# A change to a kernel

A Trainium2 kernel in Tile. Each change is traced through the code before it is run; then its result is given, and at the end why.

## The reference

~~~python
import math
import jax, jax.numpy as jnp
from jax import lax
import numpy as np
D_MODEL = 1024
BATCH = 1
SEQ = 256
DEPTH = 1
DEC_BATCH = 1
DEC_SEQ = 2048
PAST_LEN = 512
GRID_W = 64
N_HEADS = 4
HEAD_DIM = 64
V_DIM = 2 * HEAD_DIM
ATTN_WIDTH = N_HEADS * V_DIM
QK_WIDTH = N_HEADS * 2 * HEAD_DIM
N_FOUR_GROUPS = 4
FOUR_GROUP = 128
FOUR_WIDTH = N_FOUR_GROUPS * FOUR_GROUP
PROJ_WIDTH = 2 * QK_WIDTH + ATTN_WIDTH + FOUR_WIDTH
MIX_WIDTH = ATTN_WIDTH + FOUR_WIDTH
D_FF = 4 * D_MODEL
ROPE_BASE = 10000.0
ROPE_AXIS_DIM = HEAD_DIM // 2
Q_BLOCK = 128
EPS = 1e-6
kernel_name = "hybrid_diffattn_fnet_prefix_dit_step"
def rms_norm(x, g):
    xf = x.astype(jnp.float32)
    y = xf * lax.rsqrt(jnp.mean(xf * xf, axis=-1, keepdims=True) + EPS)
    return (y * g.astype(jnp.float32)).astype(x.dtype)
def adaln(cvec, w_mod, b_mod):
    m = jax.nn.silu(cvec) @ w_mod + b_mod
    return jnp.split(m[:, None, :], 6, axis=-1)
def rope_tables(n):
    rows = n // GRID_W
    row = jnp.broadcast_to(jnp.arange(rows)[:, None], (rows, GRID_W)).reshape(n).astype(jnp.float32)
    col = jnp.broadcast_to(jnp.arange(GRID_W)[None, :], (rows, GRID_W)).reshape(n).astype(jnp.float32)
    inv = ROPE_BASE ** (-jnp.arange(0, ROPE_AXIS_DIM, 2, dtype=jnp.float32) / ROPE_AXIS_DIM)
    ang_r = (row[:, None] * inv)[:, None, None, :]
    ang_c = (col[:, None] * inv)[:, None, None, :]
    return jnp.cos(ang_r), jnp.sin(ang_r), jnp.cos(ang_c), jnp.sin(ang_c)
def rotate_half_pairs(x, cos, sin):
    x1, x2 = jnp.split(x, 2, axis=-1)
    cos = cos.astype(x.dtype)
    sin = sin.astype(x.dtype)
    return jnp.concatenate([x1 * cos - x2 * sin, x2 * cos + x1 * sin], axis=-1)
def apply_axial_rope(x, tables):
    cos_r, sin_r, cos_c, sin_c = tables
    xr, xc = jnp.split(x, 2, axis=-1)
    return jnp.concatenate([rotate_half_pairs(xr, cos_r, sin_r), rotate_half_pairs(xc, cos_c, sin_c)], axis=-1)
def project(h, w_in, q_g, k_g):
    b, n, _ = h.shape
    p = h @ w_in
    q, k, v, f = jnp.split(p, [QK_WIDTH, 2 * QK_WIDTH, 2 * QK_WIDTH + ATTN_WIDTH], axis=-1)
    q = rms_norm(q.reshape(b, n, N_HEADS, 2, HEAD_DIM), q_g)
    k = rms_norm(k.reshape(b, n, N_HEADS, 2, HEAD_DIM), k_g)
    v = v.reshape(b, n, N_HEADS, V_DIM)
    f = f.reshape(b, n, N_FOUR_GROUPS, FOUR_GROUP)
    return q, k, v, f
def diff_lambda(lq1, lk1, lq2, lk2, lam_init):
    l1 = jnp.exp(jnp.sum(lq1.astype(jnp.float32) * lk1.astype(jnp.float32)))
    l2 = jnp.exp(jnp.sum(lq2.astype(jnp.float32) * lk2.astype(jnp.float32)))
    return l1 - l2 + lam_init
def diff_attention(q, k, v, lam):
    b, nq, h, _, dh = q.shape
    nblk = nq // Q_BLOCK
    scale = 1.0 / math.sqrt(dh)
    qb = q.reshape(b, nblk, Q_BLOCK, h, 2, dh).transpose(1, 0, 2, 3, 4, 5)
    def one_block(qblk):
        s = jnp.einsum('bqhmd,bkhmd->bhmqk', qblk, k).astype(jnp.float32) * scale
        p = jax.nn.softmax(s, axis=-1)
        a = p[:, :, 0] - lam * p[:, :, 1]
        return jnp.einsum('bhqk,bkhe->bqhe', a.astype(v.dtype), v)
    o = lax.map(one_block, qb)
    return o.transpose(1, 0, 2, 3, 4).reshape(b, nq, h, V_DIM)
def fourier_mix(f, w_four):
    b, n, _, _ = f.shape
    spec = jnp.fft.fft2(f.astype(jnp.float32), axes=(1, 3), norm='ortho').real.astype(f.dtype)
    return jnp.einsum('bngc,gce->bnge', spec, w_four).reshape(b, n, FOUR_WIDTH)
def merge(attn, four, subln_g, lam_init, w_out):
    b, n = attn.shape[:2]
    a = rms_norm(attn, subln_g) * (1.0 - lam_init)
    return jnp.concatenate([a.reshape(b, n, ATTN_WIDTH), four], axis=-1) @ w_out
def sq_relu_mlp(h, w1, w2):
    return jnp.square(jax.nn.relu(h @ w1)) @ w2
def setup_inputs(seed: int = 0) -> dict:
    key = jax.random.key(seed)
    ks = jax.random.split(key, 24)
    f32 = jnp.float32
    nrm = lambda k, shape, s: (jax.random.normal(k, shape, f32) * s)
    return {
        'x_prompt': nrm(ks[0], (BATCH, SEQ, D_MODEL), 1.0),
        'x_sample': nrm(ks[1], (DEC_BATCH, DEC_SEQ, D_MODEL), 1.0),
        'c': nrm(ks[2], (DEC_BATCH, D_MODEL), 1.0),
        'cache_k': nrm(ks[3], (DEC_BATCH, DEPTH, PAST_LEN, N_HEADS, 2, HEAD_DIM), 1.0),
        'cache_v': nrm(ks[4], (DEC_BATCH, DEPTH, PAST_LEN, N_HEADS, V_DIM), 1.0),
        'c_ctx': nrm(ks[5], (D_MODEL,), 1.0),
        'w_mod': nrm(ks[6], (DEPTH, D_MODEL, 6 * D_MODEL), 0.5 * D_MODEL ** -0.5),
        'b_mod': nrm(ks[7], (DEPTH, 6 * D_MODEL), 0.02),
        'norm1_g': 1.0 + nrm(ks[8], (DEPTH, D_MODEL), 0.02),
        'w_in': nrm(ks[9], (DEPTH, D_MODEL, PROJ_WIDTH), D_MODEL ** -0.5),
        'q_norm_g': 1.0 + nrm(ks[10], (DEPTH, HEAD_DIM), 0.02),
        'k_norm_g': 1.0 + nrm(ks[11], (DEPTH, HEAD_DIM), 0.02),
        'lambda_q1': nrm(ks[12], (DEPTH, HEAD_DIM), 0.1),
        'lambda_k1': nrm(ks[13], (DEPTH, HEAD_DIM), 0.1),
        'lambda_q2': nrm(ks[14], (DEPTH, HEAD_DIM), 0.1),
        'lambda_k2': nrm(ks[15], (DEPTH, HEAD_DIM), 0.1),
        'subln_g': 1.0 + nrm(ks[16], (DEPTH, V_DIM), 0.02),
        'w_four': nrm(ks[17], (DEPTH, N_FOUR_GROUPS, FOUR_GROUP, FOUR_GROUP), FOUR_GROUP ** -0.5),
        'w_out': nrm(ks[18], (DEPTH, MIX_WIDTH, D_MODEL), MIX_WIDTH ** -0.5),
        'norm2_g': 1.0 + nrm(ks[19], (DEPTH, D_MODEL), 0.02),
        'w1': nrm(ks[20], (DEPTH, D_MODEL, D_FF), D_MODEL ** -0.5),
        'w2': nrm(ks[21], (DEPTH, D_FF, D_MODEL), D_FF ** -0.5),
    }
def reference(x_prompt, x_sample, c, cache_k, cache_v, c_ctx, w_mod, b_mod, norm1_g, w_in,
              q_norm_g, k_norm_g, lambda_q1, lambda_k1, lambda_q2, lambda_k2, subln_g,
              w_four, w_out, norm2_g, w1, w2):
    xp = x_prompt
    xs = x_sample
    tables = rope_tables(xs.shape[1])
    new_k, new_v = [], []
    for l in range(DEPTH):
        lam_init = 0.8 - 0.6 * math.exp(-0.3 * l)
        lam = diff_lambda(lambda_q1[l], lambda_k1[l], lambda_q2[l], lambda_k2[l], lam_init)
        sh1, sc1, g1, sh2, sc2, g2 = adaln(c_ctx[None, :], w_mod[l], b_mod[l])
        h = rms_norm(xp, norm1_g[l]) * (1 + sc1) + sh1
        q, k, v, f = project(h, w_in[l], q_norm_g[l], k_norm_g[l])
        attn = diff_attention(q, k, v, lam)
        mix = merge(attn, fourier_mix(f, w_four[l]), subln_g[l], lam_init, w_out[l])
        xp = xp + g1 * mix
        h = rms_norm(xp, norm2_g[l]) * (1 + sc2) + sh2
        xp = xp + g2 * sq_relu_mlp(h, w1[l], w2[l])
        new_k.append(k)
        new_v.append(v)
        sh1, sc1, g1, sh2, sc2, g2 = adaln(c, w_mod[l], b_mod[l])
        h = rms_norm(xs, norm1_g[l]) * (1 + sc1) + sh1
        q, k, v, f = project(h, w_in[l], q_norm_g[l], k_norm_g[l])
        q = apply_axial_rope(q, tables)
        k = apply_axial_rope(k, tables)
        k_all = jnp.concatenate([cache_k[:, l].astype(k.dtype), k], axis=1)
        v_all = jnp.concatenate([cache_v[:, l].astype(v.dtype), v], axis=1)
        attn = diff_attention(q, k_all, v_all, lam)
        mix = merge(attn, fourier_mix(f, w_four[l]), subln_g[l], lam_init, w_out[l])
        xs = xs + g1 * mix
        h = rms_norm(xs, norm2_g[l]) * (1 + sc2) + sh2
        xs = xs + g2 * sq_relu_mlp(h, w1[l], w2[l])
    new_cache_k = jnp.stack(new_k, axis=1)
    new_cache_v = jnp.stack(new_v, axis=1)
    return (xp, xs, new_cache_k, new_cache_v)
_drawn_inputs = setup_inputs
def setup_inputs(seed=0):
    import zlib
    import numpy as np
    out = dict(_drawn_inputs(seed))
    spreads = {}
    factors = {'cache_k': 4.783,
     'cache_v': 4.024,
     'norm1_g': 3.117,
     'q_norm_g': 8.0,
     'k_norm_g': 2.759,
     'lambda_q1': 8.0,
     'lambda_k1': 3.667,
     'lambda_q2': 64.0,
     'lambda_k2': 8.0,
     'subln_g': 23.943,
     'norm2_g': 6.17}
    for name, (base, spread) in spreads.items():
        noise = np.random.default_rng([zlib.crc32(name.encode()), seed]).standard_normal(out[name].shape)
        drawn = base * np.exp(spread * noise) if base else spread * noise
        out[name] = __import__('jax').numpy.asarray(drawn.astype(out[name].dtype))
    for name, factor in factors.items():
        out[name] = (out[name] * factor).astype(out[name].dtype)
    return out
~~~

## The kernel

This version passes the check below. Parts that the changes do not touch are left out, as marked.

~~~python
import math
from contextlib import ExitStack
import numpy as np
import concourse.bass as bass
import concourse.tile as tile
from concourse import mybir
from concourse.masks import make_identity
F32 = mybir.dt.float32
F32R = mybir.dt.float32r
AF = mybir.ActivationFunctionType
ALU = mybir.AluOpType
AX = mybir.AxisListType
# ... lines 13 to 16 left out
KD = D // P
# ... lines 18 to 31 left out
def body(tc, a, out):
    nc = tc.nc
    ctx = ExitStack()
    with ctx:
# ... lines 36 to 66 left out
        nlam = cst("nlam", [P, 1])
# ... lines 68 to 98 left out
        def setup_gains(pool, lq):
# ... lines 100 to 107 left out
            nc.vector.tensor_reduce(ls, lq[:, 0:2, :], axis=AX.X, op=ALU.add)
            nc.scalar.activation(ls, ls, AF.Exp)
            nc.vector.tensor_sub(nlam, ls[:, 1:2], ls[:, 0:1])
            nc.vector.tensor_scalar_add(nlam, nlam, -LAM_INIT)
# ... lines 112 to 130 left out
        def mod_group_v(t2, pps, gi, w):
            pm = pps.tile([P, 4, 2], F32, tag="pm", name=f"pm{gi}")
            for s in range(2):
                acc = t2(f"macc{gi}_{s}")
                for k in range(KD):
# ... lines 136 to 138 left out
                    else:
                        nc.vector.scalar_tensor_tensor(acc, wk, sc, acc, op0=ALU.mult, op1=ALU.add)
# ... lines 141 to 153 left out
        def norm(pool, xt, nm, dst=None):
# ... lines 155 to 157 left out
            nc.vector.tensor_scalar(ss, ss, 1.0 / D, EPS, op0=ALU.mult, op1=ALU.add)
# ... lines 159 to 174 left out
        with ExitStack() as c1:
# ... lines 176 to 203 left out
            def squares(i, m, single=False):
# ... lines 205 to 209 left out
                nc.vector.tensor_reduce(ss[:, m * 8:m * 8 + 8], sq.rearrange("p (g d) -> p g d", d=64), axis=AX.X, op=ALU.add)
                c = slice(m * 8, m * 8 + 8) if single else slice(0, 16)
                if m == 1 or single:
                    nc.vector.tensor_scalar(ss[:, c], ss[:, c], 1.0 / 64, EPS, op0=ALU.mult, op1=ALU.add)
# ... lines 214 to 344 left out
            with tc.manual_schedule():
                with tc.tile_pool(name="p0r", bufs=3) as rows, tc.tile_pool(name="p0m", bufs=KD - 3, side="right") as more:
# ... lines 347 to 360 left out
                    for k in range(KD):
                        for gi in range(3):
                            nc.tensor.matmul(pr[gi][0:2, :], cols[:, k:k + 9:8], wm[k][:, gi * 512:gi * 512 + 512], start=(k == 0), stop=(k == KD - 1))
                        for s in range(2):
# ... lines 365 to 367 left out
                            else:
                                nc.vector.scalar_tensor_tensor(acc[s], wk, sc, acc[s], op0=ALU.mult, op1=ALU.add)
# ... lines 370 to 375 left out
                with tc.tile_pool(name="p0h", bufs=6, reuse_waits="tile") as halves:
# ... lines 377 to 399 left out
                    def h_mod(dst, pt, k, eng):
                        sc, sh = scale1[:, k, 1:2], modc[:, k, 1:2]
                        if eng is nc.vector:
                            nc.vector.tensor_scalar(dst, pt[:, k % 4, :], sc, sh, op0=ALU.mult, op1=ALU.add)
# ... lines 404 to 557 left out
        with ExitStack() as c2:
# ... lines 559 to 641 left out
            with tc.manual_schedule():
# ... lines 643 to 651 left out
                nc.gpsimd.tensor_scalar(kn[:, 0:1], ident[:, 0:1], -1.0, 0.0, op0=ALU.mult, op1=ALU.add)
# ... lines 653 to 658 left out
                def group_parts(h):
# ... lines 660 to 664 left out
                    nc.gpsimd.tensor_scalar(r[:, :, 2, :], f32(r[:, :, 1, :]), -1.0, 0.0, op0=ALU.mult, op1=ALU.add)
                    nc.gpsimd.tensor_scalar(l[:, :, 2, :], f32(l[:, :, 1, :]), -1.0, 0.0, op0=ALU.mult, op1=ALU.add)
# ... lines 667 to 722 left out
        with ExitStack() as c3_:
# ... lines 724 to 756 left out
            class Group:
# ... lines 758 to 810 left out
                def combine(self, j):
                    nk, tot = self.hd.nk, self.tot[j]
                    nc.vector.tensor_reduce(tot[:, 0:2], self.sm[j][:, :, 0:self.hd.nbk], axis=AX.X, op=ALU.add)
                    nc.vector.reciprocal(tot[:, 2:3], tot[:, 1:2])
                    (nc.vector if j and self.vcomb else nc.gpsimd).tensor_scalar(tot[:, 3:4], tot[:, 0:1], tot[:, 2:3], nlam, op0=ALU.mult, op1=ALU.mult)
                    nc.gpsimd.tensor_scalar(self.s0e[:, j:j + 1], tot[:, 0:1], tot[:, 0:1], EPS, op0=ALU.mult, op1=ALU.mult)
                    if j and self.vcomb:
                        return
                    for x in range(2):
# ... lines 820 to 824 left out
                        nc.gpsimd.tensor_scalar(p, p, tot[:, 3:4], 0.0, op0=ALU.mult, op1=ALU.add)
                        nc.gpsimd.tensor_add(d, d, p)
                def piece(self, b):
                    x = int(b * 512 >= PCUT)
                    d = self.p0[1][:, b * 512:b * 512 + 512]
                    nc.vector.scalar_tensor_tensor(d, self.p1[1, x][:, b * 512 - x * PCUT:b * 512 - x * PCUT + 512],
                                                   self.tot[1][:, 3:4], d, op0=ALU.mult, op1=ALU.add)
# ... lines 832 to 879 left out
                def o5(self):
                    nc.vector.scalar_tensor_tensor(self.oss[:, 0:2], self.oss[:, 0:2], 1.0 / P, self.s0e, op0=ALU.mult, op1=ALU.add)
                    pow_mhalf(self.oss[:, 2:4], self.oss[:, 0:2], 2)
                def o6(self):
                    for j in range(2):
                        c = slice(j * P, j * P + P)
                        nc.gpsimd.tensor_scalar(self.o[:, c], self.o[:, c], self.oss[:, 2 + j:3 + j], 0.0, op0=ALU.mult, op1=ALU.add)
                        (nc.gpsimd if self.end else nc.sync).dma_start(att[self.hd.tok0 + self.g * 2 + j][:, self.hd.hc], self.o[:, c])
            ev, GR = [], []
            def add(t, fn, *args):
# ... lines 890 to 908 left out
            for h in range(H):
                hd = Head(0, h)
                base = h * 32 * T
                add(base - 18 * T + 0.7 if h else -3.04 * T, hd.load_k)
                add(base - 14 * T + 0.7 if h else 0.9 * T, hd.load_v)
                for g in range(hd.ng):
                    gr = Group(hd, g)
                    GR.append(gr)
                    add(base - 3 * T if base else -3.03 * T, gr.qload)
                    for st in range(4):
                        j, m = divmod(st, 2)
                        t0 = base + st * T
                        for b in range(hd.nbk):
                            add(t0 + (SC["f"][m][b] - 1) * T, gr.fill, j, m, b)
                            add(t0 + (SC["r"][m][b] - 1) * T, gr.rowmax, j, m, b)
                            add(t0 + SC["e"][m][b] * T, gr.exp, j, m, b)
                        add(t0 + (CB[m] - 1) * T, gr.comb, j, m)
                        if m:
                            add(t0 + CC * T, gr.combine, j)
                    for n, kb in enumerate(range(0, hd.nkt, 2)):
                        w = base + (AVS + (0, 0, 1, 1, 1, 2, 2, 3, 3, 3)[n]) * T
                        add(w + PV["tr"][n] * T, gr.tr, kb)
                        add(w + PV["ah"][n] * T, gr.ah, kb)
                        if kb not in FULL:
                            add(w + PV["al"][n] * T, gr.al, kb)
                        add(w + PV["mu"][n] * T, gr.mul, kb)
                    w = base + (AVS + 5) * T
                    for n, fn in enumerate((gr.o1, gr.o2, gr.o3, gr.o4, gr.o5, gr.o6)):
                        if gr.last and n > 2:
                            LASTO.append(fn)
                        else:
                            add(w + (OT[1] + 0.05 if gr.last and n == 2 else OT[n]) * T, fn)
                    base += 4 * T
            add(base - 16 * T, load_wout)
# ... lines 943 to 1024 left out
        LEFT = {1: "a11", 2: "a12", 3: "s4", 4: "a22", 5: "s1", 6: "s2", 7: "s3"}
# ... lines 1026 to 1052 left out
        def w_ahead():
# ... lines 1054 to 1056 left out
            nc.vector.tensor_add(R["s1"], R["a21"], R["a22"])
            nc.vector.tensor_sub(R["s2"], R["s1"], R["a11"])
# ... lines 1059 to 1076 left out
        NTH = NT // P // 2
        seq = [i + s * NTH for i in (2, 3, 4, 5, 0, 1, 6, 7, 8) for s in range(2)]
        LAST = seq[-1]
        fss = cst("fss", [P, 4])
        with ExitStack() as c4, ExitStack() as c4x, ExitStack() as c4w:
# ... lines 1082 to 1093 left out
            def w_split(hf, k0=0, k1=KD):
                c = slice(hf * 512, hf * 512 + 512)
                wh, wl = WO[hf]
                for k in range(k0, k1):
                    nc.scalar.copy(wh[k], WOUT[k][:, c])
                    nc.vector.tensor_sub(wl[k], WOUT[k][:, c], f32(wh[k]))
            def x_load(i):
                src = a["x_prompt"][0][i * P:i * P + P] if i < 2 else a["x_sample"][0][i * P - NP:i * P - NP + P]
                if i == LAST:
                    XT[i] = [f32(ms2s.tile([P, 2, 384], F32R, tag="sh", name=f"xo{i}_{hf}", bufs=2)).rearrange("p a b -> p (a b)")[:, 0:512]
                             for hf in range(2)]
                    for hf in range(2):
                        nc.sync.dma_start(XT[i][hf], src[:, hf * 512:hf * 512 + 512])
                else:
                    XT[i] = tx.tile([P, D], F32, tag="x", name=f"xo{i}", bufs=3)
                    nc.sync.dma_start(XT[i], src)
            def mix_load(i):
                mT = tx.tile([P, 8, P], F32, tag="mT", name=f"mT{i}")
                nc.sync.dma_start(mT[:, 4:8, :], four[:, i * P:i * P + P].rearrange("(k p) t -> p k t", p=P))
                am = tx.tile([P, 512], F32, tag="am", name=f"am{i}")
                nc.sync.dma_start(am, att[i])
                M[i] = am, mT
            def mix(i, rest=False):
                am, mT = M[i]
                pm = pp.tile([P, 4, P], F32, tag="pm", name=f"pmx{i}", bufs=1)
                for k in range(4):
                    nc.tensor.transpose(pm[:, k, :], am[:, k * P:k * P + P], ident)
                nc.scalar.activation(mT[:, 0:4, :], pm, AF.Copy, scale=cols[:, 96:97])
                if rest:
                    m_split(i, 0)
                    return
                mh = tm.tile([P, KD, P], F32R, tag="mh", name=f"mh{i}")
                ml = tm.tile([P, KD, P], F32R, tag="ml", name=f"ml{i}")
                nc.vector.tensor_copy(mh, mT)
                nc.vector.tensor_sub(ml, mT, f32(mh))
                M[i] = mh, ml
            def m_split(i, k):
                mT = M[i][1]
                if i not in MS:
                    MS[i] = [tm.tile([P, KD, P], F32R, tag=f"m{x}", name=f"m{x}{i}") for x in "hl"]
                mh, ml = MS[i]
                nc.vector.tensor_copy(mh[:, k:k + 4, :], mT[:, k:k + 4, :])
                nc.vector.tensor_sub(ml[:, k:k + 4, :], mT[:, k:k + 4, :], f32(mh[:, k:k + 4, :]))
            def x_half(i, hf):
                return XT[i][hf] if i == LAST else XT[i][:, hf * 512:hf * 512 + 512]
            def out_mm(i, hf, ks=range(KD), first=True, last=True):
                mh, ml = MS.get(i) or M[i]
                if first:
                    PS[i, hf] = pp.tile([P, 512], F32, tag="po", name=f"po4_{i}_{hf}", bufs=3)
                po = PS[i, hf]
                wh, wl = WO[hf]
                for n, k in enumerate(ks):
                    mm3(po, mh[:, k, :], ml[:, k, :], wh[k], wl[k], first and not n, last and n == len(ks) - 1)
            def out_post(i, hf):
                s = 1 if i < 2 else 0
                gt = t4.tile([P, 512], F32, tag="gt", name=f"gt{i}_{hf}")
                nc.vector.tensor_mul(gt, PS.pop((i, hf)), g1[s][:, hf * 512:hf * 512 + 512])
                nc.vector.tensor_add(x_half(i, hf), x_half(i, hf), gt)
            def x_store(i):
                if i == LAST:
                    for hf in range(2):
                        nc.sync.dma_start(xnew[i][:, hf * 512:hf * 512 + 512], XT[i][hf])
                else:
                    nc.sync.dma_start(xnew[i], XT[i])
            def x_norm(i):
                XN[i] = tg.tile([P, D], F32, tag="xn", name=f"xn{i}")
                norm(t4, XT[i], f"b{i}", XN[i])
            def finish(i):
                s = 1 if i < 2 else 0
                HT[i] = mod_T(t4, pp, XN.pop(i), scale2, 24, s, f"b{i}", bufs=4)
                t = i % NTH
                b, c = t // 3, slice(t % 3 * P, t % 3 * P + P)
                if i < NTH:
                    if t == NTH - 1:
                        for p, k in ((1, 0), (2, 4)):
                            nc.sync.dma_start(hop[p][b][:, :, c], HT[i][:, k:k + 4, :])
                    return
                ha, hb = HT.pop(t), HT.pop(i)
                b11, b21, b12, b22 = ha[:, 0:4, :], ha[:, 4:8, :], hb[:, 0:4, :], hb[:, 4:8, :]
                T = [t4.tile([P, 4, P], F32, tag="ht", name=f"ht{n}_{t}", bufs=6) for n in range(4)]
                nc.gpsimd.tensor_sub(T[0], b12, b11)
                nc.gpsimd.tensor_sub(T[1], b22, T[0])
                nc.gpsimd.tensor_sub(T[2], b22, b12)
                nc.gpsimd.tensor_sub(T[3], T[1], b21)
                for p, src in ((1, b11), (6, T[1]), (2, b21), (7, T[2]), (5, T[0]), (4, T[3]), (3, b22)):
                    nc.sync.dma_start(hop[p][b][:, :, c], src)
            class Prompt:
                def __init__(self, h):
                    self.h, self.nm, self.p, self.S = h, f"p{h}", [None] * 2, [None] * 2
                def load(self):
                    h, nm = self.h, self.nm
                    kv = ms1.tile([P, 1536], F32R, tag="hr", name=f"kv{nm}", bufs=3)
                    self.K = [kv[:, m * 256:m * 256 + 256] for m in range(2)]
                    self.V = kv[:, 512:1024].rearrange("p (t x e) -> p t x e", t=2, x=2)
                    self.Q = [ms1.tile([P, 2, 256], F32R, tag="raw", name=f"q{nm}_{x}", bufs=8) for x in range(2)]
                    self.t = t4.tile([P, 26], F32, tag="pst", name=f"st{nm}")
                    for x in range(2):
                        nc.sync.dma_start(f32(self.Q[x]), qd[1][h, 0][:, x])
                    for m in range(2):
                        nc.sync.dma_start(f32(self.K[m]), kd[1][h, m])
                    nc.sync.dma_start(f32(self.V), vd[1][h])
                def bank(self, j):
                    return pp.tile([P, 512], F32, tag=("pr", "pg")[j], name=f"S{self.nm}_{j}", bufs=1)
                def scores(self):
                    for j in range(2):
                        S = self.S[j] = self.S[j] or self.bank(j)
                        for m in range(2):
                            for x in range(2):
                                nc.tensor.matmul(S[:, m * 256:m * 256 + 256], self.Q[x][:, m, j * P:j * P + P], self.K[m],
                                                 start=(x == 0), stop=(x == 1))
                def weights(self):
                    for j in range(2):
                        t = self.t[:, j * 10:j * 10 + 10]
                        S, p = self.S[j], ms2s.tile([P, 768], F32, tag="sl", name=f"pp{self.nm}_{j}", bufs=2)
                        self.p[j] = p
                        nc.vector.tensor_reduce(t[:, 0:2], S.rearrange("p (m k) -> p m k", m=2), axis=AX.X, op=ALU.max, negate=True)
                        for m in range(2):
# ... lines 1211 to 1224 stand in the diff
                    nc.scalar.copy(self.A[0], pt)
                    nc.vector.tensor_sub(self.A[1], pt, f32(self.A[0]))
                def mul(self):
                    po = pp.tile([P, 512], F32, tag="po", name=f"po{self.nm}", bufs=3)
                    for t in range(2):
                        c = slice(t * 256, t * 256 + 256)
                        mm3(po[:, 0:256], self.V[:, t, 0, :], self.V[:, t, 1, :], self.A[0][:, c], self.A[1][:, c], not t, bool(t))
                    self.o = ms2s.tile([P, 768], F32, tag="sh", name=f"o{self.nm}", bufs=2)
                    nc.scalar.copy(self.o[:, 0:256], po[:, 0:256])
                def out(self):
                    po, o, t = pp.tile([P, 512], F32, tag="pg", name=f"oo{self.nm}", bufs=1), self.o[:, 256:512], self.t
                    for j in range(2):
                        nc.tensor.transpose(po[:, j * P:j * P + P], self.o[:, j * P:j * P + P], ident)
                    nc.vector.tensor_copy(o, po[:, 0:256])
                    for j in range(2):
                        nc.scalar.activation(self.o[:, 512:512 + P], o[:, j * P:j * P + P], AF.Square, accum_out=t[:, 22 + j:23 + j])
                    nc.vector.scalar_tensor_tensor(t[:, 22:24], t[:, 22:24], 1.0 / P, t[:, 20:22], op0=ALU.mult, op1=ALU.add)
                    pow_mhalf(t[:, 24:26], t[:, 22:24], 2)
                    for j in range(2):
                        nc.gpsimd.tensor_scalar(o[:, j * P:j * P + P], o[:, j * P:j * P + P], t[:, 24 + j:25 + j], 0.0, op0=ALU.mult, op1=ALU.add)
                        nc.sync.dma_start(att[j][:, self.h * P:self.h * P + P], o[:, j * P:j * P + P])
            def prompt(slot):
                for h, gp in enumerate(PR):
                    k = slot - 2 - 2 * h
                    if k == 3:
                        gp.out()
                    elif k == 2:
                        gp.mul()
                    elif k == 1:
                        gp.tr()
                        if h < H - 2:
                            PR[h + 2].load()
                    elif k == 0:
                        gp.scores()
                        gp.weights()
            with tc.manual_schedule():
                N4 = len(seq)
                s0, s1, s2 = seq[:3]
                mix_load(s0)
                mix_load(s1)
                x_load(s0)
# ... lines 1266 to 1282 stand in the diff
                ms1 = ctx.enter_context(tc.tile_pool(name="m_s1", bufs=2, side="right"))
                ms2s = ctx.enter_context(tc.tile_pool(name="m_s2s", bufs=2, side="right", reuse_waits="tile"))
                mix_load(s2)
                x_load(s2)
                for h in range(2):
                    PR[h].load()
                out_mm(s1, 1)
                prompt(0)
                out_post(s0, 1)
                out_mm(s0, 0)
                prompt(1)
                mk_gate(pp, g1[0], 16, 0, (0,))
                out_post(s1, 1)
                mix(s2)
                out_post(s0, 0)
                x_store(s0)
                x_norm(s0)
                mix_load(seq[3])
                x_load(seq[3])
                out_mm(s1, 0)
                prompt(2)
                out_post(s1, 0)
                x_store(s1)
                x_norm(s1)
# ... lines 1307 to 1313 stand in the diff
                        mix(seq[n + 1])
                    if n < N4 - 2:
                        mix_load(seq[n + 2])
                        x_load(seq[n + 2])
                    if n == N4 - 1:
                        c4w.close()
                        c4x.close()
                        ms2 = ctx.enter_context(tc.tile_pool(name="m_s2", bufs=2, side="right", reuse_waits="tile"))
                        c5r = ExitStack()
                        hpa = c5r.enter_context(tc.tile_pool(name="m_ha", bufs=1, side="right", reuse_waits="tile"))
                    out_post(i, 0)
# ... lines 1325 to 1332 stand in the diff
                    if n == N4 - 1:
                        mlp_ahead(2)
# ... lines 1335 to 1340 stand in the diff
                        h_load(0, ORDER[n - N4 + 6])
                    if n == N4 - 3:
                        w_ahead()
                        w_load(1)
        with c5r, ExitStack() as c5:
            hp.update((p, c5.enter_context(tc.tile_pool(name=f"m_h{p}", bufs=1, reuse_waits="tile"))) for p in (3, 4, 5, 2, 7))
            t5 = c5.enter_context(tc.tile_pool(name="m_t", bufs=2, reuse_waits="tile"))
            pp = c5.enter_context(tc.tile_pool(name="m_p", bufs=2, space=PSUM, reuse_waits="tile"))
            PSB, U, G = {}, {}, {}
            def w_add(q, n):
                R = RAW[q]
                x, y, f = (("a21", "a22", nc.vector.tensor_add), ("s1", "a11", nc.vector.tensor_sub),
                           ("a11", "a21", nc.vector.tensor_sub), ("a12", "s2", nc.vector.tensor_sub))[n]
                t = t5.tile([P, 512], F32, tag=f"ws{n}", name=f"ws{n}_{q}", bufs=1)
                f(t, R[x], R[y])
                R[f"s{n + 1}"] = t
            TS = {}
            def ts_load(k):
                TS[k] = ms1.tile([P, 4, 384], F32, tag="hr", name=f"ts{k}", bufs=3).rearrange("p a b -> p (a b)").rearrange("p (n c) -> p n c", n=3)
                nc.sync.dma_start(TS[k][:, 0:2, :], w2s[:, 0, k, :].rearrange("p (n c) -> p n c", n=2))
                nc.sync.dma_start(TS[k][:, 2, :], w2s[:, 1, k, 512:1024])
            def ts_sum(k):
                b = [TS[k][:, n, :] for n in range(3)]
                nc.vector.tensor_sub(b[0], b[1], b[0])
                nc.vector.tensor_sub(b[1], b[2], b[1])
                nc.vector.tensor_sub(b[2], b[2], b[0])
            def mms(q, p):
                b = q // NF
                bank = {1: "A", 2: "A", 6: "B", 7: "B", 5: "C", 3: "C", 4: "D"}[p]
                first = p in (1, 6, 5, 4)
                if first:
                    PSB[q, bank] = pp.tile([P, 384], F32, tag=f"p{bank}", name=f"p{bank}{q}")
                ps = PSB[q, bank]
                (wh, wl), (hh, hl) = WO5[wset(q), p], HO[b, p]
                for k in range(4):
                    c = slice(k * P, k * P + P)
                    nc.tensor.matmul(ps, wh[:, c], hh[:, k, :], start=first and k == 0, stop=False, skip_group_check=True)
                    nc.tensor.matmul(ps, wh[:, c], hl[:, k, :], start=False, stop=False, skip_group_check=True)
                    nc.tensor.matmul(ps, wl[:, c], hh[:, k, :], start=False, stop=k == 3, skip_group_check=True)
                return ps
            SQ = []
            def squares():
                for q, nm, z in SQ:
                    g = t5.tile([P, 384], F32, tag=f"g{nm}", name=f"g{nm}_{q}")
                    nc.scalar.activation(g, z, AF.Relu)
                    nc.scalar.activation(g, g, AF.Square)
                    G[q, nm] = g
                SQ.clear()
            def post(q, p, ps):
                def new(nm):
                    U[q, nm] = t5.tile([P, 384], F32, tag=f"u{nm}", name=f"u{nm}_{q}")
                    return U[q, nm]
                if p == 1:
                    nc.scalar.copy(new("s"), ps)
                elif p == 6:
                    nc.vector.tensor_add(new("2"), ps, U[q, "s"])
                elif p == 2:
                    SQ.append((q, "11", ps))
                elif p == 7:
                    nc.vector.tensor_add(new("3"), ps, U[q, "s"])
                else:
                    z = new("z")
                    if p == 4:
                        nc.vector.tensor_sub(z, U[q, "3"], ps)
                    else:
                        nc.vector.tensor_add(z, ps, U[q, "3" if p == 5 else "2"])
                    SQ.append((q, {5: "22", 4: "21", 3: "12"}[p], z))
            def g_add(q, n):
                g11, g12, g21, g22 = (G[q, x] for x in ("11", "12", "21", "22"))
                t = t5.tile([P, 384], F32, tag="gs", name=f"gs{n}_{q}", bufs=4)
                if n == 0:
                    nc.gpsimd.tensor_add(t, g12, g22)
                elif n == 1:
                    nc.gpsimd.tensor_sub(t, G[q, 0], g11)
                elif n == 2:
                    nc.gpsimd.tensor_sub(t, g11, g12)
                else:
                    nc.gpsimd.tensor_sub(t, g21, G[q, 1])
                G[q, n] = t
            def g_stores(q, n):
# ... lines 1421 to 1426 left out
            def fin_norm():
# ... lines 1428 to 1432 left out
                nc.vector.tensor_scalar(fss[:, 2:3], fss[:, 2:3], 1.0 / D, EPS, op0=ALU.mult, op1=ALU.add)
# ... lines 1434 to 1542 left out
        with ExitStack() as c6:
# ... lines 1544 to 1550 left out
            def x_load(i, b):
                for j in range(3):
                    tg = target(PO[i], 3 * b + j)
                    if tg:
                        X[j] = t6.tile([P, 512], F32, tag="x", name=f"x{i}_{b}_{j}", bufs=4)
                        nc.sync.dma_start(X[j], xnew[tg[0]][:, tg[1] * 512:tg[1] * 512 + 512])
# ... lines 1557 to 1597 left out
            with tc.manual_schedule():
                pend, NM, loaded, KS = None, 7 * 24, 4, []
                for i in range(7):
                    for b in range(3):
                        ps = [pp.tile([P, 512], F32, tag="ps", name=f"ps{i}_{b}_{j}", bufs=6) for j in range(3)]
                        for k in range(16):
# ... lines 1604 to 1618 left out
                            if k == 12 and (i, b) != (6, 2):
                                x_load(i, b)
                            if (i, b, k) == (6, 2, 6):
                                x_load(i, b)
# ... lines 1623 to 1703 left out
~~~

## The check

Each version is built for the chip and then run in the instruction-level simulator with its race detector on. The run must end, and the outputs must be finite and agree with the reference within bounds. A version can fail by a data race, a semaphore race, a deadlock, NaN or inf, wrong values, a read of memory that it has not written, or a refusal by the build. The simulator fills memory that was never written with NaN and refuses most reads of bytes that still belong to an earlier tile. Tile gives a tile its slot at its first write; tiles of one tag take their slots in the order in which the code first writes them, while other ready work may be reordered; a deadlock over slots is found when the kernel is built. The race detector takes semaphore waits and drains, with what follows from them, as order. Queue order serves between TensorE's matmuls and transposes, except in the row-tile case below; on another engine it does not order a compute instruction's write after an earlier compute instruction's read, whatever the distance. It also counts as data races, when nothing orders them, two engines on one PSUM bank and 32-partition quadrant, reads included; two matmuls from different row tiles of one tiling mode into one bank and quadrant; and two Pool instructions in which different Q7 cores both read or both write the same 16 partitions, the cores being counted from each operand's start partition. A wait on an engine's compute instruction covers its earlier compute instructions. Most reads of SBUF or PSUM bytes last written under another tensor's name are refused, padding included.

## Change 1, to the kernel above

~~~diff
--- before.py
+++ after.py
@@ -1211,14 +1211,13 @@
                             nc.scalar.activation(p[:, m * 256:m * 256 + 256], S[:, m * 256:m * 256 + 256], AF.Exp, bias=t[:, m:m + 1],
                                                  accum_out=t[:, 2 + m:3 + m])
                         nc.vector.reciprocal(t[:, 4:5], t[:, 3:4])
-                        nc.gpsimd.tensor_scalar(t[:, 5:6], t[:, 2:3], t[:, 4:5], nlam, op0=ALU.mult, op1=ALU.mult)
+                        nc.vector.tensor_scalar(t[:, 5:6], t[:, 2:3], t[:, 4:5], nlam, op0=ALU.mult, op1=ALU.mult)
+                        nc.vector.scalar_tensor_tensor(p[:, 0:256], p[:, 256:512], t[:, 5:6], p[:, 0:256], op0=ALU.mult, op1=ALU.add)
                         nc.gpsimd.tensor_scalar(self.t[:, 20 + j:21 + j], t[:, 2:3], t[:, 2:3], EPS, op0=ALU.mult, op1=ALU.mult)
-                        nc.gpsimd.tensor_scalar(p[:, 256:512], p[:, 256:512], t[:, 5:6], 0.0, op0=ALU.mult, op1=ALU.add)
-                        nc.gpsimd.tensor_add(p[:, 0:256], p[:, 0:256], p[:, 256:512])
                 def tr(self):
                     pt = pp.tile([P, 512], F32, tag="pr", name=f"pt{self.nm}", bufs=1)
-                    for t in range(2):
-                        for j in range(2):
+                    for j in range(2):
+                        for t in range(2):
                             c = (t * 2 + j) * P
                             nc.tensor.transpose(pt[:, c:c + P], self.p[j][:, t * P:t * P + P], ident)
                     self.A = [ms1.tile([P, 512], F32R, tag="raw", name=f"a{x}{self.nm}", bufs=8) for x in "hl"]
@@ -1266,17 +1265,17 @@
                 x_load(s1)
                 PR = [Prompt(h) for h in range(H)]
                 PR[0].S[0] = PR[0].bank(0)
+                w_split(1, 4, 7)
                 m_split(s0, 4)
-                w_split(1, 4, 6)
                 out_mm(s0, 1, (4, 5), True, False)
-                w_split(1, 6, 8)
+                w_split(1, 7, 8)
                 mix(s0, True)
                 out_mm(s0, 1, (6, 7), False, False)
                 w_split(1, 0, 4)
                 out_mm(s0, 1, range(4), False, True)
+                mix(s1)
                 for fn in LASTO:
                     fn()
-                mix(s1)
                 mk_gate(pp, g1[0], 16, 0, (1,))
                 w_split(0)
                 kv_even.close()
@@ -1307,7 +1306,6 @@
                 finish(s0)
                 for n, i in enumerate(seq[2:], 2):
                     out_mm(i, 0)
-                    prompt(2 * n - 1)
                     if n == 7:
                         mk_gate(pp, g1[1], 16, 1)
                     if n < N4 - 1:
@@ -1325,8 +1323,8 @@
                     if n == N4 - 1:
                         mlp_ahead(0)
                     finish(seq[n - 1])
+                    prompt(2 * n - 1)
                     out_mm(i, 1)
-                    prompt(2 * n)
                     if n == N4 - 1:
                         mlp_ahead(1)
                     out_post(i, 1)
@@ -1335,6 +1333,7 @@
                     x_store(i)
                     if n < N4 - 1:
                         x_norm(i)
+                    prompt(2 * n)
                     if n == N4 - 7:
                         w_load(0)
                     if n in (N4 - 6, N4 - 5, N4 - 4):
~~~

### Trace

1. The hunks, in order.
 - `weights`: `t[:, 5:6]` moves from Pool to Vector. The Pool multiply and add on `p` become one Vector `scalar_tensor_tensor` into `p[:, 0:256]`, and the Pool write of `self.t[:, 20 + j:21 + j]` now follows it.
 - `tr`: the loops over `t` and `j` swap around the four transposes into `pt` (PSUM tag "pr").
 - Prologue: `w_split(1, 4, 7)` comes before `m_split(s0, 4)`, then `w_split(1, 7, 8)`. `mix(s1)` moves ahead of the `LASTO` calls. Tags touched include "pm", "mh" and "ml".
 - Main loop: `prompt(2 * n - 1)` moves from just after `out_mm(i, 0)` to after `finish(seq[n - 1])`.
 - Main loop: `prompt(2 * n)` moves from just after `out_mm(i, 1)` to after `x_norm(i)`. Tags include "pr", "pg", "po", "raw", "hr", "pst", "sl" and "sh"; the DRAM buffers `att[0]` and `att[1]` are touched too.

2. `weights` arithmetic. Before, `t5 = t2 * t4 * nlam`, then `p1 = p1 * t5 + 0`, then `p0 = p0 + p1`. After, the Vector line gives `p0 = p1 * t5 + p0` with the same `t5`. `nlam` is `exp(l2) - exp(l1) - LAM_INIT`, so the sign is kept. Does anything printed later need the scaled `p[:, 256:512]`? `tr` reads `self.p[j][:, t * P:t * P + P]` with `t` in 0 and 1, which is columns 0 to 255 only. That closes it.

3. Legality of the new Vector operands. Two pointer scalars in one instruction must share a dtype, as the Trainium skill's page on DVE scalar operands says; `t` and `nlam` are both F32 `[P, 1]`. All operands lie in SBUF and start at partition 0, so the two SBUF tensor inputs share a quadrant. The output of `scalar_tensor_tensor` exactly equals one input, and `piece` has that form already. `t[:, 5:6]` written on Vector and read by the next Vector instruction is a dependency on a tile, for which Tile emits the wait. Closed.

4. `tr` order. `c = (t * 2 + j) * P` gives 0, 256, 128, 384 in the new order, against 0, 128, 256, 384 before. The four blocks are disjoint, each is a whole transpose, and none accumulates. The consumer reads all of `pt` afterwards. The order is free.

5. Weight splits for `s0`. `out_mm(s0, 1, (4, 5), True, False)` reads `wh[4]`, `wh[5]`, and columns 4 and 5 of `mh`. `w_split(1, 4, 7)` writes k = 4, 5, 6, and `m_split(s0, 4)` writes columns 4 to 7. Then `w_split(1, 7, 8)` writes k = 7 before `out_mm(s0, 1, (6, 7), ...)`. The set 0 to 3 is still split before `range(4)`. Every piece has a writer before its reader.

6. `mix(s1)` before `LASTO`. Does `mix(s1)` need data that `LASTO` stores? `seq` comes from NT = 256 + 2048 = 2304, so `NTH` = 18 // 2 = 9 and `seq` = 2, 11, 3, 12, 4, 13, 5, 14, 0, 9, 1, 10, 6, 15, 7, 16, 8, 17. So `s1` = 11. `LASTO` is filled for a group with `gr.last`, and `o6` stores to `att[tok0 + g * 2 + j]`. Which group is `last` is defined in left-out lines. But `am` for 11 was already loaded by `mix_load(s1)` at the top, before `LASTO` in both versions, so the move does not change what `mix(s1)` sees. The bodies of `o3` and `o4` are left out, so their PSUM use cannot be checked here.

7. PSUM tags under the moved prompts. `scores` takes "pr" and "pg" at even slots; `tr` takes "pr" and `out` takes "pg" at odd slots; `mul` takes "po" at even slots. Relative order among prompt slots stays 3, 4, 5, ... 11. With n = 2, `prompt(4)` runs `mul` of head 0 after `out_post(i, 0)` and `out_post(i, 1)` have consumed their "po" banks, so three buffers hold no more than before. The `mk_gate` at n == 7 comes after slot 11 (n = 6). No printed line closes a slot cycle.

8. Who writes `att[0]` and `att[1]`, and when? `prompt(slot)` uses `k = slot - 2 - 2 * h`, with `gp.out()` at k == 3, so head h stores at slot 5 + 2h: heads 0, 1, 2, 3 at slots 5, 7, 9, 11. In the loop, odd slot 2n − 1 falls at n = 3, 4, 5, 6. `out` writes `att[j][:, self.h * P:self.h * P + P]`, so columns 384 to 511 of `att[0]` and `att[1]` come only from slot 11, at n = 6.

9. Who reads `att[0]` first? `mix_load(seq[n + 2])` issues `nc.sync.dma_start(am, att[i])` over all 512 columns. At n = 6 it is `seq[8]`, which by step 6 is tile 0. At n = 8 it is `seq[10]`, tile 1.

10. Order within trip n = 6.
 - Before: `out_mm(i, 0)`, then `prompt(11)` (head 3's `out`, storing to `att[0]` and `att[1]`), then `mix(seq[7])`, then `mix_load(seq[8])`. The store precedes the load.
 - After: `out_mm(i, 0)`, `mix(seq[7])`, `mix_load(0)`, `out_post(i, 0)`, `finish(seq[5])`, and only then `prompt(11)`.
 So the load of `att[0]` is written ahead of the store of head 3's columns.

11. Could dependency tracking restore the order? Tile takes dependencies from the code's order: a read traced before the write becomes a write-after-read, and the store is held behind the load. No later access can turn it into a read of the new data. Both DMAs are also issued from `nc.sync`, the load first. Could another line write `att[0][:, 384:512]` earlier? The sample groups write `att[hd.tok0 + ...]`, while prompt tiles 0 and 1 are loaded from `x_prompt` and belong to `Prompt.out`; the only printed stores to `att[0]` are those in `out`. The other three heads are in by n = 5, so exactly one quarter of the row block is missing. The suspicion stands.

12. Remaining places. Tile 1 is loaded at n = 8, after slot 11, so it is sound. At n = 5 `mix_load(seq[7])` is tile 14, untouched by prompts. `prompt(3)` at n = 2 still follows `prompt(2)`, and `PR[h + 2].load()` still precedes that head's `scores`.

13. Weighing. On every schedule that respects the code's order, the DMA of `att[0]` into `am` for tile 0 takes in 128 columns that no instruction has written yet. The memory is not raced over, since the order read-then-write is enforced. The bytes are unwritten DRAM, filled with NaN by the simulator. The first thing met is that read itself. Were it let through, the transposes, `mT` and the prompt output would carry NaN, which makes E the neighbouring outcome. The forecast is a read of never-written memory at `mix_load(0)` in trip n = 6.

Verdict before the run: it reads memory that it has not written, or goes out of bounds (chance of passing: 3 in 100).

### Result

The version produced NaN or inf.

~~~text
NonfiniteError: att0_72 has 16384 nan elements, 25%
~~~

## Trying a fix

Steps 8 to 11 found this. `att0_72` is `att[0]`; its 16384 NaN elements are 128 rows by 128 columns, 25% of 128 by 512: head 3's quarter. The load must follow `prompt(11)`; moving `mix_load` alone leaves the prompt where the change put it.

~~~diff
--- before.py
+++ after.py
@@ -1312,5 +1312,4 @@
                         mix(seq[n + 1])
                     if n < N4 - 2:
-                        mix_load(seq[n + 2])
                         x_load(seq[n + 2])
                     if n == N4 - 1:
@@ -1325,4 +1324,6 @@
                     finish(seq[n - 1])
                     prompt(2 * n - 1)
+                    if n < N4 - 2:
+                        mix_load(seq[n + 2])
                     out_mm(i, 1)
                     if n == N4 - 1:
~~~

At n = 6 the four column stores to `att[0]` now all precede its load, so Tile makes the load wait for them. `am` and `mT` keep their tile order and are still loaded a trip before `mix` reads them. No tile is added. The remaining risk is a fault hidden behind the NaN, in a later trip or in left-out code; nothing printed shows one. Chance of passing: 88 in 100.

The patched version passed the check.

The run bears out the cause, and the passing check shows no second fault behind it; the patched version was not run on a chip. The patch cures the fault and keeps both prompt moves. It gives up the early place of `mix_load` in every trip from n = 2 to 15, though only n = 6 needs that; `x_load` stays put. Tile 1's load, at n = 8, already followed slot 11.

## Why change 1 failed

The check's rule decides it: memory never written holds NaN. Tile tracks dependencies by access history in code order, so an earlier read gets no wait on a later store. Before the change, the place of `prompt(2 * n - 1)` right after `out_mm(i, 0)` protected the load. By the same code order a chip would load whatever those DRAM bytes held and use it as head 3's attention, so the harm is real; not run.

The trace in hindsight. The forecast was right on the cause, though the run reports it as NaN values. Step 10 decided it, placing `mix_load(0)` before `prompt(11)`; steps 8 and 9 supply slot 11 and `seq[8]` = 0.

Step 13 ranked the read of unwritten memory ahead of NaN values, and the check named the latter.

Step 6 left the bodies of `o3` and `o4` open because they are left out. The patched version keeps the early `mix(s1)` and passed, so that move is settled for this check, as are the weights, the transposes and the later even prompt slots. The trace named no second fault.

To carry over. When a store is moved later within a software-pipelined loop, find the trip in which its last piece is written and the trip whose prefetch reads that DRAM buffer, and compare their places: the last piece must be stored first in code order, in an earlier trip or earlier in the same one.
